# A change to a kernel

A Trainium2 kernel in raw Bass. Each change is traced through the code before it is run; then its result is given, and at the end why.

## The inputs

From the reference program:

~~~python
D_MODEL = 1024
BATCH = 1
SEQ = 512
DEPTH = 2
DEC_BATCH = 8
DEC_SEQ = 16
PAST_LEN = 128
CHUNK = 64
N_A = DEPTH // 2
N_B = DEPTH - N_A
GLA_HEADS = 4
GLA_DK = D_MODEL // 2 // GLA_HEADS
GLA_DV = D_MODEL // GLA_HEADS
GLA_RANK = 16
GLA_TAU = 16.0
GLA_BLOCK = 16
QK_W = GLA_HEADS * GLA_DK
V_W = GLA_HEADS * GLA_DV
GLA_IN = 2 * QK_W + 2 * V_W + GLA_RANK
ATT_HEADS = 16
ATT_KV_HEADS = 2
ATT_GROUP = ATT_HEADS // ATT_KV_HEADS
HEAD_DIM = D_MODEL // ATT_HEADS
KV_W = ATT_KV_HEADS * HEAD_DIM
WINDOW = 128
D_FF = 2816
CONV_W = 3
EPS = 1e-6
kernel_name = 'yoco_gla_swa_sink_convffn_stream_step'
_drawn_inputs = setup_inputs
def setup_inputs(seed: int = 0) -> dict:
    key = jax.random.key(seed)
    ks = jax.random.split(key, 32)
    f32 = jnp.float32
    def nrm(k, shape, scale=1.0):
        return jax.random.normal(k, shape, f32) * scale
    win_rows = min(WINDOW, PAST_LEN)
    return {
        'x_prompt': nrm(ks[0], (BATCH, SEQ, D_MODEL)),
        'x_sample': nrm(ks[1], (DEC_BATCH, DEC_SEQ, D_MODEL)),
        'state_gla': nrm(ks[2], (N_A, DEC_BATCH, GLA_HEADS, GLA_DK, GLA_DV)),
        'cache_k': nrm(ks[3], (DEC_BATCH, win_rows, ATT_KV_HEADS, HEAD_DIM)),
        'cache_v': nrm(ks[4], (DEC_BATCH, win_rows, ATT_KV_HEADS, HEAD_DIM)),
        'state_ffn_conv': nrm(ks[5], (DEPTH, DEC_BATCH, CONV_W - 1, 2 * D_FF)),
        'norm_mix': 1.0 + nrm(ks[6], (DEPTH, D_MODEL), 0.05),
        'norm_ffn': 1.0 + nrm(ks[7], (DEPTH, D_MODEL), 0.05),
        'norm_kv': 1.0 + nrm(ks[8], (D_MODEL,), 0.05),
        'norm_final': 1.0 + nrm(ks[9], (D_MODEL,), 0.05),
        'gla_w_in': nrm(ks[10], (N_A, D_MODEL, GLA_IN), D_MODEL ** -0.5),
        'gla_w_g2': nrm(ks[11], (N_A, GLA_RANK, QK_W), GLA_RANK ** -0.5),
        'gla_b_g2': nrm(ks[12], (N_A, QK_W), 0.1),
        'gla_g_onorm': 1.0 + nrm(ks[13], (N_A, GLA_DV), 0.05),
        'gla_w_out': nrm(ks[14], (N_A, V_W, D_MODEL), V_W ** -0.5),
        'w_kv': nrm(ks[15], (D_MODEL, 2 * KV_W), D_MODEL ** -0.5),
        'att_w_q': nrm(ks[16], (N_B, D_MODEL, ATT_HEADS * HEAD_DIM), D_MODEL ** -0.5),
        'att_sinks': nrm(ks[17], (N_B, ATT_HEADS), 1.0),
        'att_w_o': nrm(ks[18], (N_B, ATT_HEADS * HEAD_DIM, D_MODEL), (ATT_HEADS * HEAD_DIM) ** -0.5),
        'ffn_w_up': nrm(ks[19], (DEPTH, D_MODEL, 2 * D_FF), D_MODEL ** -0.5),
        'ffn_conv_w': nrm(ks[20], (DEPTH, CONV_W, 2 * D_FF), CONV_W ** -0.5),
        'ffn_conv_b': nrm(ks[21], (DEPTH, 2 * D_FF), 0.02),
        'ffn_w_down': nrm(ks[22], (DEPTH, D_FF, D_MODEL), D_FF ** -0.5),
    }
def setup_inputs(seed=0):
    import zlib
    import numpy as np
    out = dict(_drawn_inputs(seed))
    spreads = {}
    factors = {'att_sinks': 8.0, 'ffn_conv_b': 2.986}
    for name, (base, spread) in spreads.items():
        noise = np.random.default_rng([zlib.crc32(name.encode()), seed]).standard_normal(out[name].shape)
        drawn = base * np.exp(spread * noise) if base else spread * noise
        out[name] = __import__('jax').numpy.asarray(drawn.astype(out[name].dtype))
    for name, factor in factors.items():
        out[name] = (out[name] * factor).astype(out[name].dtype)
    return out
~~~

## The kernel

This version passes the check below. Parts that the changes do not touch are left out, as marked.

~~~python
from contextlib import ExitStack
import concourse.bass as bass
from concourse import mybir
ALU = mybir.AluOpType
ACT = mybir.ActivationFunctionType
AX = mybir.AxisListType
F32 = mybir.dt.float32
F32R = mybir.dt.float32r
BF16 = mybir.dt.bfloat16
D = 1024
SEQ = 512
NS, SL = 8, 16
T = SEQ + NS * SL
KT = D // 128
TT = T // 128
HALF = T // 2
# ... lines 17 to 21 left out
NIT = FT // 2
CW = SEQ + 2 + NS * (SL + 2)
CC = CW - 2
NH, HD, KVH, WIN, CH = 16, 64, 2, 128, 64
EPS = 1e-6
def build(nc, A, O):
    ctx = ExitStack()
    with ctx:
        top = [16512]
        def at(name, shape, dt, offset):
            return nc.alloc_sbuf_tensor_at(name, shape, dt, offset=offset)
# ... lines 33 to 45 left out
        def sem(name):
            return ctx.enter_context(nc.semaphore(name))
        x_area, xs_area = area(4 * KT * T), area(8 * KT * T)
        X = at("x_res", [128, KT, T], F32, x_area)
# ... lines 50 to 57 left out
        DH = at("d_hi", [128, 2, D], F32R, d_area)
        DL = at("d_lo", [128, 2, D], F32R, d_area + 8 * D)
        e_area = area(12 * KT * T)
        ident = sb("ident", [128, 128])
        ones = sb("ones", [128, 128])
        RB = sb("rstd_cols", [128, T])
        RT = sb("rstd_rows", [128, TT])
        ss_area = area(4 * T)
        SS = at("sum_sq", [128, T], F32, ss_area)
        NVEC = 54
        NW = sb("vectors", [128, NVEC])
        CWT = sb("conv_taps", [128, 4, 2 * FT])
# ... lines 70 to 77 left out
        SSH = sb("head_sq", [128, 20])
        RH = sb("head_rstd", [128, 20])
        EO = sb("even_odd", [128, 2])
# ... lines 81 to 85 left out
        NM = sb("neg_max", [128, 2, 4])
        SE = sb("sink_exp", [128, 2, 4])
        ES = sb("exp_sum", [128, 2, 4])
# ... lines 89 to 95 left out
        SQ = at("squares", [128, 2, T], F32, e_area + 12 * KT * T - 8 * T)
# ... lines 97 to 129 left out
        YHF = [at(f"gated_hi_last{j}", [128, T], F32R, fo[0] - size([128, 4, CC], F32) + 4 * CC * j) for j in range(2)]
        YLF = [at(f"gated_lo_last{j}", [128, T], F32R, fo[0] - size([128, 4, CC], F32) + 4 * CC * (2 + j)) for j in range(2)]
# ... lines 132 to 134 left out
        TLC = fb("tail_cols", [128, NIT, 4, 18])
        TLR = fb("tail_rows", [72, NIT, 128])
# ... lines 137 to 139 left out
        KCR = at("cache_k_rows", [128, NS, KVH, 2, HD], F32, e_area)
        P = at("probs", [128, 2, 4 * 3 * CH], F32, e_area)
        KTD = at("keys_cols", [128, KVH, SEQ], F32, e_area + 8192)
        VP = at("v_prompt", [128, TT - 1, KVH, HD], F32, e_area + 12288)
        QS = at("seq_queries", [128, NS, KVH, 4 * SL], F32, e_area + 14336)
        PTA = at("probs_cols_window", [128, 2, 512], F32, e_area + 18432)
        PTB = at("probs_cols_own", [128, 2, 512], F32, e_area + 22528)
        KCT = at("seq_keys_cols", [128, KVH, NS, WIN + SL], F32, e_area + 26624)
        QF = at("q_cols", [128, KT // 2, T // CH, 2, CH], F32, e_area + 35840)
        KD = at("keys_twice", [128, TT, KVH, 2, HD], F32, d_area)
        V4 = at("v_new_rows", [128, KVH, HD], F32, d_area + 5120)
# ... lines 151 to 158 stand in the diff
        s_const = sem("s_const")
        s_xin = [[sem(f"s_xin{t}_half{f}") for t in range(TT)] for f in range(2)]
        xsq_done = sem("xsq_done")
        s_raw = [sem("s_raw0"), sem("s_raw1")]
        s_draw = sem("s_draw")
        s_setup = sem("s_setup")
        full = sem("full")
        free = sem("free")
# ... lines 167 to 170 left out
        dlo = sem("dlo")
# ... lines 172 to 174 left out
        ss_done = sem("ss_done")
        rt_sq = sem("rt_sq")
        rstd = sem("rstd")
# ... lines 178 to 215 left out
        silu = sem("silu")
        y_done = sem("y_done")
        yh = sem("yh")
        yl = sem("yl")
        st_c = sem("st_c")
# ... lines 221 to 227 stand in the diff
        r_free = sem("r_free")
        v_free = sem("v_free")
        gated_r = sem("gated_r")
        s_out = sem("s_out")
        s_sink = sem("s_sink")
# ... lines 233 to 239 stand in the diff
        qz = sem("qz")
        a_sc = sem("a_sc")
        a_chain = sem("a_chain")
        a_sum = sem("a_sum")
        a_nm = sem("a_nm")
# ... lines 245 to 255 left out
        w_in = A["gla_w_in"][0]
# ... lines 257 to 259 left out
        pieces += [(A["gla_w_out"][0], 256 * n) for n in range(4)]
        later = {T_KV // 2: (A["w_kv"], 0)}
        later.update({T_AQ // 2 + n: (A["att_w_q"][0], 256 * n) for n in range(4)})
        later.update({T_AO // 2 + n: (A["att_w_o"][0], 256 * n) for n in range(4)})
        U_C, U_X, U_RS, U_GL, U_KQ, U_Z = 0, 1, 9, 10, 12, 20
        X_SLOTS, RS_SLOT, GL_SLOT = (2, 3, 0), 2, 1
        U_OT, U_WO = 24, 29
        FFN_UNITS = 6 + 12 * (NIT - 1) + 2 + KT
        U_KV = U_WO + KT + FFN_UNITS
        U_Q, U_KT, U_KC = U_KV + 4, U_KV + 8, U_KV + 10
        U_AO = U_KC + 6
        U_F = [U_WO + KT, U_AO + KT]
        U_Y = U_F[1] + FFN_UNITS
        XF = [KT, 4 * KT]
# ... lines 274 to 280 stand in the diff
        SC_B, TR_B, O_B, ST_B, VR_B = 2, 3, 5, (4, 6, 7), (0, 1)
        def group_end(n):
            if n < 0:
                return 2 * TT
            return min(2 * TT + (26 * (n + 1) + 7) // 15, GROUPS) if n < STEPS - TT else min(22 + n, GROUPS)
# ... lines 286 to 289 left out
        V_MIX, V_FFN, V_KV, V_FIN, V_ON, V_BG = 0, 16, 32, 40, 48, 50
        def unit(u, n=HALF):
# ... lines 292 to 296 left out
        def round_tile(act, n0, i=0, inc=1):
# ... lines 298 to 300 left out
            act.activation(WH[:, n0 % 4, :, :], WRAW[:, p0 % 2, :, half:half + 128],
                           ACT.Copy).then_inc(hi_done, inc)
# ... lines 303 to 308 left out
        def fm_tile(pe, n0, u0, i=0, wstep=4, ustep=4, fresh=None, release=False):
# ... lines 310 to 330 left out
        def tm_unit(pe, n0, u0, groups, i=0, fresh=None, release=False):
# ... lines 332 to 344 left out
        def stat_cols(pe, u, norm):
            pe.wait_ge(ss_done, (KT + 1) * norm)
# ... lines 347 to 352 left out
        def load_table(act, f):
            if tables[0]:
                act.wait_ge(s_table, tables[0])
            act.activation(TBL[:, :], eps[:, 0:1], f).then_inc(s_table, 1)
            tables[0] += 1
        def root_cols(act, u):
            act.wait_ge(full, u + 1)
            act.activation(halves(RB[:, :]), unit(u), ACT.Sqrt, bias=eps[:, 0:1], scale=1.0 / D).then_inc(rt_sq, 1)
# ... lines 361 to 363 left out
        SSF = sb("final_sums", [128, TT])
        TBL = sb("table_out", [128, 1])
        eps = EPSC = sb("eps", [128, 2])
        EV = sb("bands", [128, 4])
        assert top[0] <= 229344, top[0]
        def invert(v, count):
            v.wait_ge(rt_sq, count + 1)
            v.reciprocal(RB[:, :], RB[:, :]).then_inc(rstd, 1)
        def round_x(act, k, vec):
            act.activation(XH[:, k, :], X[:, k, :], ACT.Copy, scale=NW[:, vec + k:vec + k + 1]).then_inc(xh_done, 1)
        def rest_x(v, k, vec, base):
            v.wait_ge(xh_done, base + k + 1)
            v.scalar_tensor_tensor(out=XL[:, k, :], in0=X[:, k, :], scalar=NW[:, vec + k:vec + k + 1],
                                   in1=f32(XH[:, k, :]), op0=ALU.mult, op1=ALU.subtract).then_inc(xl_done, 1)
        def square_x(act, k, norm, k2=None, i=0):
            n = (KT + 1) * (norm - 1) + k
            if n:
                act.wait_ge(ss_done, n + 4 * i)
            x = X[:, k, :] if k2 is None else X[:, bass.ds(k2, 1), :].rearrange("p a t -> p (a t)")
            act.activation(SQ[:, k % 2, :], x, ACT.Square).then_inc(sq_done, 1)
# ... lines 384 to 405 left out
        def clear_sums(pool, norm):
            pool.wait_ge(full, STATS_READ[norm])
            pool.memset(SS[:, :], 0.0).then_inc(ss_done, 1)
        def add_squares(pool, k, norm, i=0):
            n = (KT + 1) * (norm - 1) + k
            pool.wait_ge(sq_done, KT * (norm - 1) + k + 1 + 4 * i)
            pool.wait_ge(ss_done, n + 1 + 4 * i)
            pool.tensor_tensor(SS[:, :], SS[:, :], SQ[:, k % 2, :], ALU.add).then_inc(ss_done, 1)
        def add_x(v, m, u0, i=0, ustep=12, inc=1):
            v.wait_ge(full, u0 + 1 + ustep * i)
            v.tensor_tensor(halves(X[:, m, :]), halves(X[:, m, :]), unit(u0), ALU.add).then_inc(free, inc)
        def fu(i0):
            return 0 if i0 == 0 else 6 + 12 * (i0 - 1)
        def fpos(first, last=False):
            if last:
                return [0, 1], list(range(4, 12)), [2, 3]
            return ([1, 3], None, [4, 5]) if first else ([0, 1], list(range(2, 10)), [10, 11])
        TAILS = (range(6), range(6, NIT))
        def ffn_pe(pe, L):
            t0, u0 = T_F[L], U_F[L]
            def up(js, us, base, i0, i, first):
                for j, u in zip(js, us):
                    fm_tile(pe, t0 + 4 * i0 + j, u0 + base + u, i, 4, 12, fresh=XLF[L] if first and j == 0 else None)
                    if first and j == 0:
                        stat_cols(pe, u0 + 2, NORM_F[L])
            def down(base, us, i0, i):
                for m, u in enumerate(us):
                    w = u0 + base + u
                    if m == 0:
                        pe.wait_ge(yl, 2 * (NIT * L + i0) + 2 + 2 * i)
                    pe.wait_ge(dlo, 4 * (NIT * L + i0) + m // 2 + 1 + 4 * i)
                    pe.wait_ge(free, w - 3 + 12 * i)
                    for k in range(2):
                        for a, (wt, y) in enumerate(((DH, YH), (DH, YL), (DL, YH))):
                            for f in range(2):
                                mm = pe.matmul(PS[:, 2 * (w % 4) + f, 0:HALF], wt[:, k, 128 * m:128 * m + 128],
# ... lines 442 to 464 stand in the diff
                b = fu(i0)
                up([0, 1], gu, b, i0, i, first)
                if final:
                    up([2, 3], vu, b, i0, i, first)
                if du:
                    down(b, du, i0 - 1, i)
                if not final:
                    up([2, 3], vu, b, i0, i, first)
            pe.wait_ge(s_str, 96 * (L + 1))
            pe.wait_ge(free, u0 - 3)
            for n in range(NIT):
                b = 2 * (u0 % 4) + n // 8
                pe.transpose(PS[:, b, 64 * (n % 8):64 * (n % 8) + 64], STR[:, n, :], ident[0:64, 0:64])
            for c in range(4):
                o = 64 * (NIT - 8) + 2 * FT * c
                mm = pe.transpose(PS[:, b, o:o + 2 * FT], CRAW[:, c, :], ident[0:2 * FT, 0:2 * FT])
            mm.then_inc(full, 1)
            step(0, 0, True)
# ... lines 483 to 497 stand in the diff
                w = u0 + u
                if first and j == 0:
                    invert(v, RC[NORM_F[L]])
                    v.wait_ge(rstd, RC[NORM_F[L]] + 1)
                    inc = 2
# ... lines 503 to 505 left out
                if j == 0 and not first:
                    v.wait_ge(tl_g, 2 * (NIT * L + i0) + 2 * i)
# ... lines 508 to 511 left out
                nb = SEQ - HALF
                v.tensor_tensor(UB[:, j, 2:2 + HALF], PS[:, b, 0:HALF], RB[:, 0:HALF], ALU.mult)
                v.tensor_tensor(UB[:, j, 2 + HALF:2 + SEQ], PS[:, b + 1, 0:nb], RB[:, HALF:SEQ], ALU.mult)
                v.tensor_tensor(UB[:, j, SEQ + 2:CW].rearrange("p (s c) -> p s c", s=NS)[:, :, 2:2 + SL],
                                PS[:, b + 1, nb:HALF].rearrange("p (s c) -> p s c", s=NS),
                                RB[:, SEQ:T].rearrange("p (s c) -> p s c", s=NS), ALU.mult).then_inc(free, inc)
            def tile_col(j, i0, i):
                return (FT if j >= 2 else 0) + j % 2 + 2 * i0 + 2 * i
            def conv_taps(j, i0, i):
# ... lines 521 to 523 left out
                v.scalar_tensor_tensor(out=CB[:, j, :], in0=UB[:, j, 1:1 + CC], scalar=CWT[:, 1, bass.ds(c, 1)],
                                       in1=CB[:, j, :], op0=ALU.mult, op1=ALU.add).then_inc(conv, 1)
                v.wait_ge(conv, 2 * n + 1 + 8 * i)
                v.scalar_tensor_tensor(out=CB[:, j, :], in0=UB[:, j, 2:2 + CC], scalar=CWT[:, 2, bass.ds(c, 1)],
                                       in1=CB[:, j, :], op0=ALU.mult, op1=ALU.add).then_inc(conv, 1)
            def gate(j, i0, i):
# ... lines 530 to 535 left out
                v.tensor_tensor(Y[:, j, SEQ:T].rearrange("p (s c) -> p s c", s=NS), a, b, ALU.mult).then_inc(y_done, 1)
            def rest_y(j, i0, i):
# ... lines 538 to 540 left out
                v.tensor_tensor(lo[:, :] if i0 == NIT - 1 else lo, Y[:, j, :], f32(hi[:, :] if i0 == NIT - 1 else hi),
                                ALU.subtract).then_inc(yl, 1)
            def rest_down(c, i0, i):
                v.wait_ge(dhi, 4 * (NIT * L + i0) + c + 1 + 4 * i)
                v.tensor_tensor(DL[:, :, 256 * c:256 * c + 256], DRAW[:, :, 256 * c:256 * c + 256],
                                f32(DH[:, :, 256 * c:256 * c + 256]), ALU.subtract).then_inc(dlo, 1)
# ... lines 547 to 565 left out
            def add_down(i0, i, du):
                for m, u in enumerate(du):
                    add_x(v, m, u0 + fu(i0) + u, i)
# ... lines 569 to 572 left out
            def step(i0, i):
                _, du, vu = fpos(False)
                gate_tiles(i0, i, False, True)
                add_down(i0, i, du)
                value_tiles(i0, i, vu, True, True)
            def first_step():
                gate_tiles(0, 0, True, True)
                for c in range(4):
                    rest_down(c, 0, 0)
                value_tiles(0, 0, fpos(True)[2], True, True)
            def last_step():
                _, du, vu = fpos(False, True)
# ... lines 585 to 590 stand in the diff
            v.tensor_copy(STC[:, 0:8, :].rearrange("p n c -> p (n c)"), PS[:, b, :])
            v.tensor_copy(STC[:, 8:NIT, :].rearrange("p n c -> p (n c)"), PS[:, b + 1, 0:64 * (NIT - 8)]).then_inc(st_c, 1)
            v.tensor_copy(CWT[:, :, :].rearrange("p c t -> p (c t)"),
                          PS[:, b + 1, 64 * (NIT - 8):64 * (NIT - 8) + 8 * FT]).then_inc(free, 1)
            v.wait_ge(st_c, L + 1)
            first_step()
            with v.Fori(0, NIT - 2) as i:
# ... lines 598 to 603 stand in the diff
                add_x(v, m, u0 + b + m)
                if 0 < m < 7 and nextvec is not None:
# ... lines 606 to 617 stand in the diff
                c = (FT if j >= 2 else 0) + j % 2 + 2 * i0 + 2 * i
                act.wait_ge(free, w + 1 + 12 * i)
                act.activation(CB[:, j, :], UB[:, j, 0:CC], ACT.Identity, scale=CWT[:, 0, bass.ds(c, 1)],
                               bias=CWT[:, 3, bass.ds(c, 1)]).then_inc(t0_done, 1)
            def do_silu(j, i0, i):
                act.wait_ge(conv, 8 * (NIT * L + i0) + 2 * j + 2 + 8 * i)
                act.activation(CB[:, j, :], CB[:, j, :], ACT.Silu).then_inc(silu, 1)
            def round_y(j, i0, i):
                act.wait_ge(y_done, 2 * (NIT * L + i0) + j + 1 + 2 * i)
                hi = YHF[j][:, :] if i0 == NIT - 1 else YH[:, j, :]
                act.activation(hi, Y[:, j, :], ACT.Copy).then_inc(yh, 1)
            def round_down(c, i0, i):
                act.activation(DH[:, :, 256 * c:256 * c + 256], DRAW[:, :, 256 * c:256 * c + 256],
                               ACT.Copy).then_inc(dhi, 1)
            def step(i0, i, first=False, ahead=True):
                final = i0 == NIT - 1
                gu, du, vu = fpos(first, final)
                b = fu(i0)
# ... lines 636 to 659 left out
                for c in range(4):
                    if c == 0:
                        act.wait_ge(s_draw, 16 * (n + 1) + 16 * i)
                    if du:
                        act.wait_ge(full, u0 + b + du[2 * c + 1] + 1 + 12 * i)
# ... lines 665 to 668 left out
            step(0, 0, True)
            with act.Fori(0, NIT - 2) as i:
                step(1, i)
            step(NIT - 1, 0, ahead=not last)
            b = fu(NIT - 1) + 12
# ... lines 674 to 680 stand in the diff
            def gather(jj, w, i0, i):
                pool.wait_ge(free, w + 1 + 12 * i)
                a = slice(2 * jj, 2 * jj + 2)
                to = TLC[:, bass.ds(i0 + i, 1), a, :].rearrange("p o a c -> p (o a) c")
                pool.tensor_tensor(to[:, :, 0:2], UB[:, a, SEQ:SEQ + 2],
                                   ones[:, 0:4].rearrange("p (a r) -> p a r", a=2), ALU.mult)
                pool.tensor_tensor(to[:, :, 2:18].rearrange("p a (s r) -> p a s r", s=NS),
                                   UB[:, a, SEQ + 2:CW].rearrange("p a (s c) -> p a s c", s=NS)[:, :, :, SL:SL + 2],
# ... lines 689 to 695 stand in the diff
            step(0, 0, True)
            with pool.Fori(0, NIT - 2) as i:
                step(1, i)
            step(NIT - 1, 0)
        def conv_loads(sp, L):
            for j in range(4):
                src = A["state_ffn_conv"][L].rearrange("s r (h n two c) -> (s r) h n two c", h=2, two=2, c=128)
                sp.dma_start(STR[16 * j:16 * j + 16, :, :], src[:, j // 2, :, j % 2, :]).then_inc(s_str, 16)
# ... lines 704 to 717 stand in the diff
                for q in range(2):
                    p0 = t0 // 2 + 2 * i0 + q
                    sp.wait_ge(lo_done, 2 * p0 - 2 + 4 * i)
                    src = A["ffn_w_up"][L].rearrange("(k p) n -> p k n", p=128)
                    sp.dma_start(WRAW[:, p0 % 2, :, :], src[:, :, bass.ds(q * DFF + 256 * i0 + 256 * i, 256)])\
                        .then_inc(s_raw[p0 % 2], 16)
                n = NIT * L + i0
                if n:
                    sp.wait_ge(dlo, 4 * n + 4 * i)
                sp.dma_start(DRAW[:, :, :], A["ffn_w_down"][L].rearrange("(t p) n -> p t n", p=128)
# ... lines 728 to 736 left out
        def att_sp(sp):
# ... lines 738 to 742 left out
            sp.wait_ge(s_tout, 128)
            for dup in range(2):
                for g in range(KVH):
                    sp.dma_start(KCR[:, :, g, dup, :], A["cache_k"][:, :, g, :].rearrange("s k d -> k s d")).then_inc(s_cache, 16)
            later_piece(sp, T_AQ // 2 + 2)
            sp.wait_ge(free, U_Q)
# ... lines 749 to 751 left out
            sp.dma_start(VC[:, :, :, :].rearrange("p s g d -> p s (g d)"),
                         A["cache_v"].rearrange("s k g d -> k s (g d)")).then_inc(s_vn, 16)
# ... lines 754 to 759 left out
            for s in range(NS):
                r = slice(SL * s, SL * s + SL)
                sp.dma_start(O["k_s"][s, WIN - SL:WIN], KD[r, TT - 1, :, 0, :]).then_inc(s_out, 16)
                sp.dma_start(O["v_s"][s, WIN - SL:WIN], V4[r, :, :]).then_inc(s_out, 16)
            sp.dma_start(O["k_p"][0], KD[:, TT - 2, :, 0, :]).then_inc(s_out, 16)
            sp.dma_start(O["v_p"][0], VP[:, TT - 2, :, :]).then_inc(s_out, 16)
# ... lines 766 to 780 left out
        def att_pe(pe):
            for j in range(2):
                tm_unit(pe, T_KV, U_KV + j, TMU[j], fresh=2 * KT if j == 0 else None)
            pe.wait_ge(ss_done, (KT + 1) * 2)
# ... lines 785 to 788 left out
            mm.then_inc(s_stat, 1)
# ... lines 790 to 792 left out
            mm.then_inc(s_stat, 1)
# ... lines 794 to 905 left out
            for n in range(1, NATT + 3):
                if n < NATT:
                    scores(n)
                if n == NATT + 1:
                    pe.wait_ge(lo_done, T_AO + 1)
                    pe.wait_ge(a_ex, NATT - 1)
                    pe.wait_ge(a_ol, 2 * HALF // CH)
# ... lines 913 to 959 left out
        def att_dve(v):
            v.wait_ge(rt_sq, RC[2] + 1)
            v.reciprocal(RT[:, :], RT[:, :]).then_inc(rstd, 1)
            v.wait_ge(rstd, RC[2] + 1)
            for j, groups in enumerate(TMU):
                u = U_KV + j
                v.wait_ge(full, u + 1)
                if j == 1:
                    v.wait_ge(rt_sq, RC[2] + 2)
# ... lines 969 to 981 left out
            v.wait_ge(s_tout, 128)
# ... lines 983 to 987 left out
            v.tensor_tensor(SKT[:, :], SKB[:, :], HB[:, :], ALU.mult).then_inc(sink_v, 1)
# ... lines 989 to 991 left out
            def maxima(n):
# ... lines 993 to 1004 left out
                v.tensor_reduce(m, sc, AX.X, ALU.max, negate=True).then_inc(a_chain, 1)
# ... lines 1006 to 1009 left out
            def normalise(n):
# ... lines 1011 to 1018 left out
                v.tensor_tensor(p, p, ES[:, b, :].rearrange("p (j k) -> p j k", k=1).to_broadcast([128, 4, w]), ALU.mult)                    .then_inc(a_p, 1)
# ... lines 1020 to 1031 left out
            v.reciprocal(RB[:, :], RB[:, :]).then_inc(rstd, 1)
            v.wait_ge(rstd, RC[2] + 2)
            for j in range(KT):
# ... lines 1035 to 1050 left out
                v.scalar_tensor_tensor(out=QF[:, j // 2, :, j % 2, :].rearrange("p (a c) q -> p a c q", a=2),
                                       in0=unit(u_q(j)).rearrange("p a (c q) -> p a c q", q=CH),
                                       scalar=HD ** -0.5, in1=RB[:, :].rearrange("p (a c q) -> p a c q", a=2, q=CH),
                                       op0=ALU.mult, op1=ALU.mult).then_inc(free, 1)
# ... lines 1055 to 1069 left out
        def att_act(act):
            load_table(act, ACT.Sqrt)
            act.wait_ge(s_stat, 1)
            act.activation(RT[:, :], PS[:, STAT_ROWS, 0:TT], ACT.Sqrt, bias=eps[:, 0:1], scale=1.0 / D).then_inc(rt_sq, 1)
            act.wait_ge(s_stat, 2)
            for f in range(2):
                mm = act.activation(RB[:, f * HALF:(f + 1) * HALF], PS[:, STAT_COLS + f, 0:HALF], ACT.Sqrt,
                                    bias=eps[:, 0:1], scale=1.0 / D)
            mm.then_inc(rt_sq, 1)
# ... lines 1079 to 1090 left out
            def exponentials(n):
# ... lines 1092 to 1096 left out
                for j in range(4):
                    c, y = (j % 2, j // 2) if n < NPR else (j // 2, j % 2)
                    act.activation(probs(n, w * j, w), PS[:, score_bank(n) + c, w * y:w * y + w], ACT.Exp,
                                   bias=NM[:, b, j:j + 1], accum_out=ES[:, b, j:j + 1])
                act.activation(SE[:, b, :], SE[:, b, :], ACT.Exp).then_inc(a_ex, 1)
            def to_sbuf(n):
# ... lines 1103 to 1106 left out
                if key_parts(n)[0]:
                    act.activation(PTA[:, b, :], PS[:, prob_bank(0), :], ACT.Copy).then_inc(a_pt, 1)
                else:
                    act.activation(PTB[:, b, 0:256], PS[:, prob_bank(1), 0:256], ACT.Copy).then_inc(a_pt, 1)
            def round_out(n):
                act.wait_ge(a_o, n + 1)
                i_, oh, _ = heads_out(n)
                act.activation(oh, i_, ACT.Copy).then_inc(a_oh, 1)
            act.wait_ge(full, U_KC + 2)
            for n in range(NATT + 4):
                if n >= 4:
                    round_out(n - 4)
                if 2 <= n < NATT + 2:
                    to_sbuf(n - 2)
                if n < NATT:
                    exponentials(n)
                if n == 2:
# ... lines 1124 to 1169 stand in the diff
        def vector_loads(act):
            vecs = ((0, A["norm_mix"].rearrange("l (k p) -> (l k) p", p=128)),
                    (16, A["norm_ffn"].rearrange("l (k p) -> (l k) p", p=128)),
                    (32, A["norm_kv"].rearrange("(k p) -> k p", p=128)),
                    (40, A["norm_final"].rearrange("(k p) -> k p", p=128)),
                    (48, A["gla_g_onorm"][0].rearrange("(k p) -> k p", p=128)),
                    (50, A["gla_b_g2"][0].rearrange("(k p) -> k p", p=128)))
            for r, v in vecs:
                act.dma_start(NRAW[r:r + v.shape[0], :], v).then_inc(s_const, 16)
        def front_sp(sp):
            xp = A["x_prompt"][0].rearrange("(t p) d -> p t d", p=128)
            xs = A["x_sample"].rearrange("s l d -> (s l) d")
            for f in range(2):
                c = slice(D // 2 * f, D // 2 * f + D // 2)
# ... lines 1184 to 1191 left out
            sp.dma_start(G2[0:RANK, :], A["gla_w_g2"][0]).then_inc(s_g2, 16)
            sp.wait_ge(free, U_X + KT)
            sp.dma_start(XSP, X[:, :, :]).then_inc(s_spill, 16)
# ... lines 1195 to 1199 left out
            def state_in(h):
                if h:
                    sp.wait_ge(s_sout, 16 * h)
                sp.dma_start(S0[:, :, :], A["state_gla"][0, :, h].rearrange("s p d -> p s d")).then_inc(s_s0, 16)
            def state_out(h):
                sp.wait_ge(st_done, 8 * h + 4)
                sp.dma_start(O["gla_s"][0, :, h].rearrange("s p d -> p s d"), S0[:, :, :]).then_inc(s_sout, 16)
            def last_state_out(h):
                sp.wait_ge(st_done, 8 * h + 8)
                sp.dma_start(O["gla_p"][0, 0, h], ST[:, :]).then_inc(s_pout, 16)
            p_vr = T_VR // 2
            for p in range(2, p_vr + 4):
                piece(p)
                if p == 2:
                    sp.dma_start(SKB[:, :], A["att_sinks"].to_broadcast([128, NH])).then_inc(s_sink, 16)
                    for o, c in (("k_s", "cache_k"), ("v_s", "cache_v")):
                        sp.dma_start(O[o][:, 0:WIN - SL], A[c][:, SL:WIN]).then_inc(s_out, 16)
# ... lines 1217 to 1230 left out
            sp.dma_start(X[:, :, :], XSP).then_inc(s_xback, 16)
# ... lines 1232 to 1236 left out
        def front_pool(pool):
            pool.memset(ident[:, :], 0.0).then_inc(s_setup, 1)
            pool.memset(ones[:, :], 1.0).then_inc(s_setup, 1)
# ... lines 1240 to 1271 left out
            for l, (v, ns, w) in enumerate(views):
                sup = w if l == 0 else 2 * w
                pool.affine_select(out=v, in_=v, compare_op=ALU.is_ge, fill=0.0, base=0,
                                   pattern=[[-sup, ns], [0, w]], channel_multiplier=1).then_inc(s_mask, 1)
# ... lines 1276 to 1279 left out
            for l, (v, ns, w) in list(enumerate(views))[1:]:
                pool.affine_select(out=v, in_=v, compare_op=ALU.is_ge, fill=0.0, base=w - 1,
                                   pattern=[[2 * w, ns], [0, w]], channel_multiplier=-1).then_inc(s_mask, 1)
# ... lines 1283 to 1300 left out
        def front_pe(pe):
            pe.wait_ge(s_setup, 7)
            pe.wait_ge(s_const, 16 * 6)
            pe.transpose(PS[:, 0, 0:NVEC], NRAW[:, :], ident[0:NVEC, 0:NVEC]).then_inc(full, 1)
# ... lines 1305 to 1324 left out
            for k in range(KT):
                if k + 3 < KT:
                    to_columns(k + 3)
                if k == KT - 1:
                    pe.wait_ge(free, U_X + 7)
                    pe.wait_ge(rstd, 2)
# ... lines 1331 to 1376 left out
        def front_dve(v):
            v.wait_ge(s_setup, 7)
            v.wait_ge(full, 1)
            v.tensor_copy(NW[:, :], PS[:, 0, 0:NVEC]).then_inc(free, 1)
            v.wait_ge(free, 1)
            for k in range(KT):
                x = x_columns(k)
                v.wait_ge(xh_done, k + 1)
                v.scalar_tensor_tensor(out=XL[:, k, :], in0=x, scalar=NW[:, V_MIX + k:V_MIX + k + 1],
                                       in1=f32(XH[:, k, :]), op0=ALU.mult, op1=ALU.subtract).then_inc(xl_done, 1)
                v.tensor_copy(X[:, k, :], x).then_inc(free, 1)
# ... lines 1388 to 1391 left out
                if k == 3:
                    v.tensor_reduce(EO[:, 0:1], EV[:, :], AX.X, ALU.add).then_inc(dve, 1)
                    v.wait_ge(dve, 1)
                    v.tensor_scalar(EO[:, 1:2], EO[:, 0:1], -1.0, 1.0, ALU.mult, ALU.add).then_inc(dve, 1)
                if k == 4:
                    v.wait_ge(xsq_done, 2 * TT)
                    v.tensor_tensor(RT[:, :], SSH[:, 0:TT], SSH[:, TT:2 * TT], ALU.add).then_inc(xsq_done, 1)
                    rest_tile(v, 2)
                if k == 5:
                    v.wait_ge(rt_sq, 1)
                    v.reciprocal(RT[:, :], RT[:, :]).then_inc(rstd, 1)
                    v.wait_ge(rstd, 1)
                    for t in range(TT):
                        mm = v.tensor_scalar(SS[:, 128 * t:128 * t + 128], ident[:, :], RT[:, t:t + 1], None, ALU.mult)
                    mm.then_inc(rstd, 1)
            rest_tile(v, 3)
            v.wait_ge(full, U_GL + 2)
            v.wait_ge(rt_sq, 2)
            v.tensor_tensor(halves(GLS[0:RANK, :]), PS[0:RANK, 2 * GL_SLOT:2 * GL_SLOT + 2, 0:HALF],
                            halves(RB[0:RANK, :]), ALU.mult).then_inc(free, 3)
# ... lines 1412 to 1492 left out
        def front_act(act):
            def squares(n):
# ... lines 1495 to 1498 left out
                act.activation(SQ[:, n % 2, 0:D // 2], XIN[:, t, D // 2 * f:D // 2 * f + D // 2], ACT.Square,
                               accum_out=SSH[:, n:n + 1]).then_inc(xsq_done, 1)
# ... lines 1501 to 1594 left out
        def gla_pe(pe):
            pe.wait_ge(s_mask, NMASK)
            def scores(n):
# ... lines 1598 to 1607 left out
                pe.transpose(PS[:, TR_B, 0:128], kr(s)[:, 128 * g:128 * g + 128], ident[:, :]).then_inc(tr_full, 1)
# ... lines 1609 to 1663 left out
        def gla_sums(v, h):
# ... lines 1665 to 1668 left out
            v.tensor_tensor_scan(B16[:, :], M16[:, :], LA[:, h, :], 0.0, ALU.mult, ALU.add).then_inc(cum, 1)
            v.tensor_tensor_scan(B128[:, :], M128[:, :], LA[:, h, :], 0.0, ALU.mult, ALU.add).then_inc(cum, 1)
# ... lines 1671 to 1681 left out
        def gla_operands(v, h):
# ... lines 1683 to 1685 left out
            v.tensor_tensor(qd(s), qd(s), QK[:, H + h, :], ALU.mult).then_inc(prep, 1)
# ... lines 1687 to 1701 left out
        def pool_kr(pool, h):
# ... lines 1703 to 1710 left out
            pool.tensor_tensor(kr(s)[:, SEQ:T].rearrange("p (s t) -> p s t", t=SL),
                               bs[:, :, SL - 1:SL].to_broadcast([128, NS, SL]), bs, ALU.subtract).then_inc(argk, 1)
        def pool_operands(pool, h):
# ... lines 1714 to 1716 left out
            pool.tensor_tensor(QI[:, s, :], QI[:, s, :], QK[:, H + h, 0:SEQ], ALU.mult).then_inc(prepp, 1)
# ... lines 1718 to 1733 left out
        def gla_exps(act, h):
# ... lines 1735 to 1751 left out
            act.activation(kr(s), kr(s), ACT.Exp, scale=c).then_inc(exps, 1)
        def gla_level_exps(act, h):
# ... lines 1754 to 1757 left out
            if s == 0:
                act.activation(LEV0[:, :, :], LEV0[:, :, :], ACT.Exp, scale=c).then_inc(expl, 1)
            else:
                act.activation(LEV1[:, :, :], LEV1[:, :, :], ACT.Exp, scale=c)
                act.activation(LEV1C[:, :], LEV1C[:, :], ACT.Exp, scale=c).then_inc(expl, 1)
        def gla_dve(v):
            def mask(n):
# ... lines 1765 to 1768 left out
                if g == TT - 1:
                    v.tensor_tensor(AT[:, n % 2, :], PS[:, SC_B, 0:128], MASK[:, 0, :], ALU.mult).then_inc(att, 1)
# ... lines 1771 to 1778 left out
            def after(n):
# ... lines 1780 to 1785 left out
                v.tensor_tensor(r, PS[:, O_B, 0:DV], r, ALU.mult).then_inc(og, 1)
                for x in range(4 if j == 0 else 1):
# ... lines 1788 to 1801 left out
                    else:
                        v.wait_ge(st_done, cnt)
                        v.scalar_tensor_tensor(out=ST[:, :], in0=ST[:, :], scalar=DEC[:, h % 2, j - 1:j],
                                               in1=PS[:, b, 0:DV], op0=ALU.mult, op1=ALU.add).then_inc(st_done, 1)
# ... lines 1806 to 1829 left out
        def gla_act(act):
            def keys(n):
# ... lines 1832 to 1834 left out
                if GO[n % TT] == TT - 1:
                    act.activation(KTK[:, 2 * (n % 2), :], PS[:, TR_B, 0:128], ACT.Copy, scale=EO[:, 0:1])
                    act.activation(KTK[:, 2 * (n % 2) + 1, :], PS[:, TR_B, 0:128], ACT.Copy,
                                   scale=EO[:, 1:2]).then_inc(kt_done, 1)
                else:
                    act.activation(KTK[:, 2 * (n % 2), :], PS[:, TR_B, 0:128], ACT.Copy).then_inc(kt_done, 1)
# ... lines 1841 to 1885 left out
        def _(pool):
            front_pool(pool)
            ffn_pool(pool, 0)
            clear_sums(pool, 2)
            for k in range(KT):
                add_squares(pool, k, 2)
            clear_sums(pool, 3)
            att_pool(pool)
            with pool.Fori(0, 2) as i:
# ... lines 1895 to 1900 stand in the diff
            ffn_act(act, 0, False, V_KV, 2)
            att_act(act)
            ffn_act(act, 1, True, None, None)
            final_act(act)
        @block.vector
        def _(v):
# ... lines 1907 to 1910 left out
            final_dve(v)
# ... lines 1912 to 1924 left out
def kernel(**inputs):
# ... lines 1926 to 1929 left out
    arrays, A, O = {}, {}, {}
    for name in INPUTS:
        a = np.ascontiguousarray(inputs[name])
        arrays[f"in_{name}_dram"] = a
        A[name] = nc.dram_tensor(f"in_{name}_dram", a.shape, mybir.dt.from_np(a.dtype), kind="ExternalInput").ap()
    for i, (name, shape) in enumerate(OUTPUTS):
        O[name] = nc.dram_tensor(f"out_{i}_dram", shape, F32, kind="ExternalOutput").ap()
# ... lines 1937 to 1939 left out
~~~

## The check

Each version is built for the chip and then run in the instruction-level simulator with its race detector on. The run must end, and the outputs must be finite and agree with the reference within bounds. A version can fail by a data race, a semaphore race, a deadlock, NaN or inf, wrong values, a read of memory that it has not written, or a refusal by the build. The simulator fills memory that was never written with NaN and refuses most reads of bytes that still belong to an earlier tile.

## Change 1, to the kernel above

~~~diff
--- before.py
+++ after.py
@@ -151,8 +151,7 @@
         VN = at("v_new", [SL, NS, KVH, HD], F32, d_area + 6144)
         VC = at("cache_v", [128, NS, KVH, HD], F32, DRAW_AREA)
         VS = at("v_shifted", [128, TT - 1, KVH, HD], F32, k_area)
-        NFB = at("norm_final_rows", [128, D], F32, xs_area + 4 * KT * T)
-        FSQ = at("final_squares", [128, D], F32, e_area + 12 * KT * T - 8 * T)
+        XN = at("x_normed", [128, KT, T], F32, xs_area + 4 * KT * T)
         YO = at("y_rows", [128, TT, D], F32, xs_area)
         PS = ctx.enter_context(nc.psum_tensor("ps", [128, 8, 512], F32))
         XSP = nc.dram_tensor("x_spill", [128, KT, T], F32, kind="Internal").ap()
@@ -221,7 +220,11 @@
         tl_g = sem("tl_g")
         s_str = sem("s_str")
         s_tout = sem("s_tout")
-        ysq = sem("ysq")
+        xn_done = sem("xn_done")
+        last_sq = sem("last_sq")
+        ss_part = sem("ss_part")
+        y_low = sem("y_low")
+        y_high = sem("y_high")
         s_stat = sem("s_stat")
         s_table = sem("s_table")
         vr_full = sem("vr_full")
@@ -233,7 +236,6 @@
         s_cache = sem("s_cache")
         s_vs = sem("s_vs")
         s_vn = sem("s_vn")
-        s_nfb = sem("s_nfb")
         s_y = sem("s_y")
         azero = sem("azero")
         sink_v = sem("sink_v")
@@ -274,7 +276,8 @@
         XLF = [KT, 4 * KT]
         NORM_F = [1, 3]
         RC = [0, 2, 3, 5, 6]
-        STATS_READ = [0, U_GL + 2, U_F[0] + 3, U_Q + 1]
+        STATS_READ = [0, U_GL + 2, U_F[0] + 3, U_Q + 1, U_F[1] + 3]
+        END_BANK, FIRST_BANK = 2 * ((U_Y - 1) % 4) + 1, 2 * ((U_Y - 2) % 4) + 1
         GO = [TT - 1] + list(range(TT - 1))
         STEPS = H * TT
         GROUPS = 2 * STEPS
@@ -442,23 +445,29 @@
                                                y[:, k, f * HALF:(f + 1) * HALF],
                                                start=(k == 0 and a == 0), stop=(k == 1 and a == 2))
                     mm.then_inc(full, 1)
+            def tails(u0):
+                pe.wait_ge(tl_g, 2 * NIT * (L + 1))
+                for q, ns in enumerate(TAILS):
+                    u = u0 + q
+                    pe.wait_ge(free, u - 3)
+                    for j, n in enumerate(ns):
+                        mm = pe.transpose(PS[0:72, 2 * (u % 4) + j // 4, 128 * (j % 4):128 * (j % 4) + 128],
+                                          TLC[:, n, :, :].rearrange("p a b -> p (a b)"), ident[:, :])
+                    mm.then_inc(full, 1)
             def last_down(base):
                 n = NIT * (L + 1)
-                for ms, k in ((range(4), 0), (range(4), 1), (range(4, 8), None)):
-                    for m in ms:
-                        w = u0 + base + m
-                        pe.wait_ge(yl, 2 * n - (1 if k == 0 else 0))
-                        if k != 1:
-                            pe.wait_ge(dlo, 4 * (n - 1) + m // 2 + 1)
-                            pe.wait_ge(free, w - 3)
-                        for kk in ([k] if k is not None else [0, 1]):
-                            for a, (wt, y) in enumerate(((DH, YHF), (DH, YLF), (DL, YHF))):
-                                for f in range(2):
-                                    mm = pe.matmul(PS[:, 2 * (w % 4) + f, 0:HALF], wt[:, kk, 128 * m:128 * m + 128],
-                                                   y[kk][:, f * HALF:(f + 1) * HALF],
-                                                   start=(kk == 0 and a == 0), stop=(kk == 1 and a == 2))
-                        if k != 0:
-                            mm.then_inc(full, 1)
+                for m in range(KT):
+                    w = u0 + base + m
+                    pe.wait_ge(yl, 2 * n)
+                    pe.wait_ge(dlo, 4 * (n - 1) + m // 2 + 1)
+                    pe.wait_ge(free, w - 3)
+                    for k in range(2):
+                        for a, (wt, y) in enumerate(((DH, YHF), (DH, YLF), (DL, YHF))):
+                            for f in range(2):
+                                mm = pe.matmul(PS[:, 2 * (w % 4) + f, 0:HALF], wt[:, k, 128 * m:128 * m + 128],
+                                               y[k][:, f * HALF:(f + 1) * HALF],
+                                               start=(k == 0 and a == 0), stop=(k == 1 and a == 2))
+                    mm.then_inc(full, 1)
             def step(i0, i, first=False):
                 final = i0 == NIT - 1
                 gu, du, vu = fpos(first, final)
@@ -483,15 +492,13 @@
             with pe.Fori(0, NIT - 2) as i:
                 step(1, i)
             step(NIT - 1, 0)
-            last_down(fu(NIT - 1) + 12)
-            pe.wait_ge(tl_g, 2 * NIT * (L + 1))
-            for q, ns in enumerate(TAILS):
-                u = u0 + FFN_UNITS - 2 + q
-                pe.wait_ge(free, u - 3)
-                for j, n in enumerate(ns):
-                    mm = pe.transpose(PS[0:72, 2 * (u % 4) + j // 4, 128 * (j % 4):128 * (j % 4) + 128],
-                                      TLC[:, n, :, :].rearrange("p a b -> p (a b)"), ident[:, :])
-                mm.then_inc(full, 1)
+            b = fu(NIT - 1) + 12
+            if L == 0:
+                last_down(b)
+                tails(u0 + b + KT)
+            else:
+                tails(u0 + b)
+                last_down(b + 2)
         def ffn_dve(v, L, last, nextvec, nextx):
             t0, u0 = T_F[L], U_F[L]
             def evac(j, u, i, i0, first):
@@ -585,6 +592,14 @@
                 gate_tiles(NIT - 1, 0, False, not last)
                 value_tiles(NIT - 1, 0, vu, not last, False)
                 add_down(NIT - 1, 0, du)
+            def copy_tails(u0):
+                for q, ns in enumerate(TAILS):
+                    u = u0 + q
+                    v.wait_ge(full, u + 1)
+                    o = TLR[:, ns[0]:ns[-1] + 1, :].rearrange("p n c -> p (n c)")
+                    v.tensor_copy(o[:, 0:512], PS[0:72, 2 * (u % 4), :])
+                    v.tensor_copy(o[:, 512:128 * len(ns)], PS[0:72, 2 * (u % 4) + 1, 0:128 * len(ns) - 512])\
+                        .then_inc(free, 1)
             v.memset(UB[:, :, 0:2], 0.0)
             v.wait_ge(full, u0 + 1)
             b = 2 * (u0 % 4)
@@ -598,6 +613,9 @@
                 step(1, i)
             last_step()
             b = fu(NIT - 1) + 12
+            if last:
+                copy_tails(u0 + b)
+                b += 2
             for m in range(8):
                 if m == 7 and nextvec is not None:
                     rest_x(v, 6, nextvec, nextx)
@@ -606,12 +624,8 @@
                     rest_x(v, m - 1, nextvec, nextx)
             if nextvec is not None:
                 rest_x(v, 7, nextvec, nextx)
-            for q, ns in enumerate(TAILS):
-                u = u0 + FFN_UNITS - 2 + q
-                v.wait_ge(full, u + 1)
-                o = TLR[:, ns[0]:ns[-1] + 1, :].rearrange("p n c -> p (n c)")
-                v.tensor_copy(o[:, 0:512], PS[0:72, 2 * (u % 4), :])
-                v.tensor_copy(o[:, 512:128 * len(ns)], PS[0:72, 2 * (u % 4) + 1, 0:128 * len(ns) - 512]).then_inc(free, 1)
+            if not last:
+                copy_tails(u0 + b + KT)
         def ffn_act(act, L, last, nextvec, nextnorm):
             t0, u0 = T_F[L], U_F[L]
             def tap0(j, i0, i, w):
@@ -674,7 +688,9 @@
             for m in range(8 if nextnorm is not None else 0):
                 act.wait_ge(free, u0 + b + m + 1)
                 round_x(act, m, nextvec)
-            for m in range(8 if nextnorm is not None else 0):
+                if m >= 5:
+                    square_x(act, m - 5, nextnorm)
+            for m in range(3, 8 if nextnorm is not None else 0):
                 square_x(act, m, nextnorm)
         def ffn_pool(pool, L):
             u0 = U_F[L]
@@ -689,7 +705,7 @@
                                    ones[:, 0:4 * NS].rearrange("p (a s r) -> p a s r", a=2, s=NS), ALU.mult)\
                     .then_inc(tl_g, 1)
             def step(i0, i, first=False):
-                gu, du, vu = fpos(first)
+                gu, du, vu = fpos(first, i0 == NIT - 1)
                 b = fu(i0)
                 gather(0, u0 + b + gu[1], i0, i)
                 gather(1, u0 + b + vu[1], i0, i)
@@ -704,14 +720,12 @@
             sp.dma_start(CRAW[:, 0:3, :], A["ffn_conv_w"][L].rearrange("c (t p) -> t c p", p=128)).then_inc(s_str, 16)
             sp.dma_start(CRAW[:, 3, :], A["ffn_conv_b"][L].rearrange("(t p) -> t p", p=128)).then_inc(s_str, 16)
         def tail_stores(sp, L):
-            sp.wait_ge(free, U_F[L] + FFN_UNITS)
+            sp.wait_ge(free, U_F[L] + FFN_UNITS - (KT if L else 0))
             for j in range(4):
-                tail_store(sp, L, j)
-        def tail_store(sp, L, j):
-            for o, r in ((O["conv_p"][L, 0], slice(18 * j, 18 * j + 2)),
-                         (O["conv_s"][L].rearrange("s r c -> (s r) c"), slice(18 * j + 2, 18 * j + 18))):
-                sp.dma_start(o.rearrange("r (h n two c) -> r h n two c", h=2, two=2, c=128)[:, j // 2, :, j % 2, :],
-                             TLR[r, :, :]).then_inc(s_tout, 16)
+                for o, r in ((O["conv_p"][L, 0], slice(18 * j, 18 * j + 2)),
+                             (O["conv_s"][L].rearrange("s r c -> (s r) c"), slice(18 * j + 2, 18 * j + 18))):
+                    sp.dma_start(o.rearrange("r (h n two c) -> r h n two c", h=2, two=2, c=128)[:, j // 2, :, j % 2, :],
+                                 TLR[r, :, :]).then_inc(s_tout, 16)
         def ffn_sp(sp, L):
             t0 = T_F[L]
             def step(i0, i):
@@ -1124,46 +1138,83 @@
                     round_tile(act, T_AQ + 4 + KT - 1)
             square_and_resplit(act, T_AO, U_AO, 3, V_FFN + KT)
         def final_pe(pe):
-            for t in range(TT):
+            def turn(t, ks):
                 u = U_Y + t
-                pe.wait_ge(free, u - 3)
-                for k in range(KT):
+                for k in ks:
                     if t == 0:
-                        pe.wait_ge(free, U_Y - 2 - KT + k + 1)
+                        pe.wait_ge(xn_done, k + 1)
                     mm = pe.transpose(PS[:, 2 * (u % 4) + k // 4, 128 * (k % 4):128 * (k % 4) + 128],
-                                      X[:, k, 128 * t:128 * t + 128], ident[:, :])
-                mm.then_inc(full, 1)
+                                      XN[:, k, 128 * t:128 * t + 128], ident[:, :])
+                return mm
+            def sum_rows(src, bank, ts):
+                for t in ts:
+                    mm = pe.matmul(PS[:, bank, 400 + t:401 + t], src[:, 128 * t:128 * t + 128], ones[:, 0:1],
+                                   start=True, stop=True)
+                return mm.then_inc(s_stat, 1)
+            pe.wait_ge(free, U_Y - 3)
+            turn(0, range(KT - 1))
+            pe.wait_ge(free, U_Y - 2)
+            turn(1, range(KT - 1))
+            pe.wait_ge(ss_done, (KT + 1) * 3 + KT)
+            pe.wait_ge(free, U_Y)
+            sum_rows(SS, END_BANK, range(TT))
+            pe.wait_ge(last_sq, 1)
+            sum_rows(SQ[:, (KT - 1) % 2, :], FIRST_BANK, [0])
+            turn(0, [KT - 1]).then_inc(full, 1)
+            sum_rows(SQ[:, (KT - 1) % 2, :], END_BANK - 1, range(1, TT))
+            turn(1, [KT - 1]).then_inc(full, 1)
+            pe.wait_ge(rt_sq, RC[4] + 1)
+            turn(2, range(KT)).then_inc(full, 1)
+            pe.wait_ge(rt_sq, RC[4] + TT)
+            turn(3, range(KT)).then_inc(full, 1)
+            pe.wait_ge(y_low, 1)
+            pe.wait_ge(y_high, 1)
+            turn(4, range(KT)).then_inc(full, 1)
         def final_act(act):
             load_table(act, ACT.Sqrt)
+            for m in range(KT):
+                act.wait_ge(free, U_Y - KT + m + 1)
+                if m < KT - 1:
+                    square_x(act, m, 4)
+                act.activation(XN[:, m, :], X[:, m, :], ACT.Copy, scale=NW[:, V_FIN + m:V_FIN + m + 1]).then_inc(xn_done, 1)
+            act.wait_ge(s_stat, 3)
+            act.activation(SSF[:, :], PS[:, END_BANK, 400:400 + TT], ACT.Identity, bias=eps[:, 0:1],
+                           scale=1.0 / D).then_inc(ss_part, 1)
+            act.wait_ge(ss_part, 1)
+            def root(t):
+                act.wait_ge(s_stat, 4 if t == 0 else 5)
+                act.activation(RT[:, t:t + 1], PS[:, END_BANK - 1 if t else FIRST_BANK, 400 + t:401 + t], ACT.Sqrt, bias=SSF[:, t:t + 1],
+                               scale=1.0 / D).then_inc(rt_sq, 1)
+            def rows_low(t):
+                act.wait_ge(rstd, RC[4] + t + 1)
+                act.wait_ge(full, U_Y + t + 1)
+                act.activation(YO[:, t, 0:512], PS[:, 2 * ((U_Y + t) % 4), :], ACT.Copy,
+                               scale=RT[:, t:t + 1]).then_inc(y_low, 1)
+            root(0)
+            rows_low(0)
+            for t in range(1, TT):
+                root(t)
+            for t in range(1, TT):
+                rows_low(t)
+        def final_dve(v):
+            v.wait_ge(ss_done, (KT + 1) * 3 + KT - 1)
+            v.wait_ge(free, U_Y)
+            v.tensor_tensor(SQ[:, (KT - 1) % 2, :], X[:, KT - 1, :], X[:, KT - 1, :], ALU.mult).then_inc(last_sq, 1)
             for t in range(TT):
-                u = U_Y + t
-                act.wait_ge(full, u + 1)
-                if t:
-                    act.wait_ge(ysq, t)
-                act.activation(FSQ[:, :], rows_unit(u), ACT.Square, accum_out=SSF[:, t:t + 1]).then_inc(ysq, 1)
-                act.wait_ge(ysq, t + 1)
-                act.activation(RT[:, t:t + 1], SSF[:, t:t + 1], ACT.Sqrt, bias=eps[:, 0:1], scale=1.0 / D).then_inc(rt_sq, 1)
-        def rows_unit(u):
-            return PS[:, 2 * (u % 4):2 * (u % 4) + 2, :].rearrange("p b c -> p (b c)")
-        def final_dve(v):
-            v.wait_ge(s_nfb, 16)
-            for t in range(TT):
-                u = U_Y + t
                 v.wait_ge(rt_sq, RC[4] + t + 1)
                 v.reciprocal(RT[:, t:t + 1], RT[:, t:t + 1]).then_inc(rstd, 1)
                 v.wait_ge(rstd, RC[4] + t + 1)
-                v.scalar_tensor_tensor(out=YO[:, t, :], in0=rows_unit(u), scalar=RT[:, t:t + 1], in1=NFB[:, :],
-                                       op0=ALU.mult, op1=ALU.mult).then_inc(free, 1)
+                v.wait_ge(full, U_Y + t + 1)
+                v.tensor_scalar(YO[:, t, 512:D], PS[:, 2 * ((U_Y + t) % 4) + 1, :], RT[:, t:t + 1], None,
+                                ALU.mult).then_inc(y_high, 1)
         def final_sp(sp):
             yp = O["y_p"][0].rearrange("(t p) d -> p t d", p=128)
             ys = O["y_s"].rearrange("s l d -> (s l) d")
-            sp.wait_ge(full, U_F[1] + fu(NIT - 1) + 12)
-            sp.dma_start(NFB[:, :], A["norm_final"].rearrange("(o n) -> o n", o=1).to_broadcast([128, D])).then_inc(s_nfb, 16)
+            tail_stores(sp, 1)
             for t in range(TT):
-                sp.wait_ge(free, U_Y + t + 1)
+                sp.wait_ge(y_low, t + 1)
+                sp.wait_ge(y_high, t + 1)
                 sp.dma_start(yp[:, t, :] if t < TT - 1 else ys, YO[:, t, :]).then_inc(s_y, 16)
-                if t < 4:
-                    tail_store(sp, 1, t)
             sp.wait_ge(s_y, 16 * TT)
             sp.wait_ge(s_tout, 2 * 128)
             sp.wait_ge(s_out, 16 * N_OUT)
@@ -1895,6 +1946,9 @@
                 for k in range(4):
                     add_squares(pool, k, 3, i)
             ffn_pool(pool, 1)
+            clear_sums(pool, 4)
+            for k in range(KT - 1):
+                add_squares(pool, k, 4)
         @block.scalar
         def _(act):
             front_act(act)
~~~

### Trace

1. Diff in order.
 - Buffers: NFB and FSQ go; XN [128,8,640] F32 sits at xs_area + 4·KT·T.
 - Semaphores: ysq and s_nfb go; xn_done, last_sq, ss_part, y_low, y_high arrive.
 - STATS_READ gains `U_F[1] + 3`; END_BANK and FIRST_BANK appear.
 - ffn_pe: `tails` becomes a function; last_down uses plain order; layer 1 runs tails before last_down.
 - ffn_dve: copy_tails, placed to match.
 - ffn_act: squares 0..2 of the next norm move among the round_x calls.
 - ffn_pool: the last step uses `fpos(first, i0 == NIT - 1)`.
 - tail_stores waits KT units earlier for layer 1; tail_store is folded in.
 - final_pe/act/dve/sp are rewritten; pool gains clear_sums(4) and seven add_squares.

2. Numbers. FT = 22 and NIT = 11, so FFN_UNITS = 6+120+2+8 = 136 and fu(10) = 114. U_WO = 29, U_F[0] = 37, U_KV = 173, U_Q = 177, U_KC = 183, U_AO = 189, U_F[1] = 197, U_Y = 333. Layer 1: tails take units 323 and 324, downs 325..332. END_BANK = 2·(332%4)+1 = 1; FIRST_BANK = 2·(331%4)+1 = 7. Turns 0..4 take units 333..337: banks 2/3, 4/5, 6/7, 0/1, 2/3.

3. Unit order in layer 1. PE: `tails(u0 + b)` with b = 126, then `last_down(b + 2)`. DVE: copy_tails(u0+126), `b += 2`, add_x at 325+m. Both run 323..332, so the full and free counts agree. Layer 0 has 126..133 down and 134, 135 tails on both sides. Tail unit 323 waits free ≥ 320, so its bank predecessor 319 is freed. Down 325 waits free ≥ 322, freeing 321.

4. Could the tails in front of the downs deadlock? They need tl_g ≥ 44. The last pool step waits for free through units u0+115 and u0+117, since last fpos gives gu [0,1] and vu [2,3]. Value tile j=3 is unit u0+114+3, and DVE evacuates it before add_down, so UB is complete at that count. No cycle.

5. Layer 0 squares now start at m = 5, while downs 6 and 7 may still read YHF/YLF. Does SQ overlap them? SQ is the last 5120 bytes of e_area. YHF and YLF lie in the 10496 bytes that end at `fo[0]`, and TLC and TLR come afterwards from the same allocator. The printed lines leave out the start of fo; known FFN buffers ahead of SQ are consistent with ending below it. Old code already squared while tails read TLC and stores read TLR, so those are clear of SQ, and YHF lies below them. The square's ordering: square 0 waits ss_done 9, square 1 waits 10 (the clear), square 2 waits 11 (add 0). The pool clear follows ffn_pool(0), which depends on earlier free only. X[:,0..2] are final by then. Squares 3..7 follow by `range(3, 8 ...)`, so sq_done still totals eight.

6. Norm 4 counts. After norm 3, ss_done = 27 and sq_done = 24. Clear waits full ≥ 200, after the stat matmuls on unit 199 have read SS; it gives 28. Adds k = 0..6 wait sq_done 25..31 and give 29..35. PE waits 3·9+8 = 35: exact. Act square m waits 27+m: m = 2 needs 29, add 0, before reusing slot 0; m = 6 needs 33, add 4.

7. The seventh-index tile. DVE writes SQ slot 1 after ss_done ≥ 34, which is add 5, the last reader of slot 1; act never squares m = 7. `free ≥ U_Y` waits its own add_x of X[:,7]. PE reads the slot only after last_sq. Good.

8. XN aliasing. xs_area holds two regions of 20480 bytes; YO (5·1024·4 = 20480) fills the first, XN the second. The old split of x in that region is read by the up matmuls. Act writes XN[:,0] at free ≥ 326, so down 325 had finished on PE; the Trainium skill states matmuls complete in program order, so all up matmuls are done. PE waits xn_done k+1 in turn 0 before every first read; turn 1 reads only tiles already waited for, and its k = 7 comes after turn 0's k = 7. The norm weights come from NW columns 40..47, loaded at `(40, A["norm_final"]...)` and transposed at the front, so removing NFB loses nothing.

9. PSUM in the final. Turn 0 starts at free ≥ 330 (unit 329, banks 2/3, freed). Turn 1 starts at 331 (unit 330, banks 4/5). The sums start at free ≥ 333, so banks 0, 1 and 7 are idle. SS sums go to bank 1, columns 400..404; t = 0's last square to bank 7, column 400; t = 1..4 to bank 0, columns 401..404. Each matmul is a closed start/stop group; clearing bits leaves data, as the Trainium skill says, so clearing by the neighbours does no harm.

10. Does act read a bank PE is writing? SSF reads bank 1 after s_stat 3; attention gave exactly 2 before. Root 0 reads bank 7 after s_stat 4 while PE writes banks 3, 0 and 5. Turn 2 (6/7) waits rt_sq ≥ RC[4]+1 = 7, so root 0 is finished. Roots 1..4 read bank 0 after s_stat 5; turn 3 (0/1) waits rt_sq ≥ 11. Turn 4 (2/3) waits y_low ≥ 1 and y_high ≥ 1. For each t, act reads the even bank and DVE the odd one. No same-bank pair remains.

11. Deadlock walk. Turn 0 needs xn_done 7, hence free 332, which comes from downs PE already issued. Sums need ss_done 35, hence act square 6, also available. last_sq needs ss_done 34, which that covers, and DVE; root 0 needs s_stat 4; DVE inverts it; rows_low(0) needs full 334, issued after s_stat 4 without further waits on act. Roots 1..4 then need s_stat 5, issued likewise. Turn 3 needs the roots, and act issues these before rows_low(1). It closes.

12. Values. SSF = partial/D + eps, and RT = sqrt(last/D + SSF), inverted by DVE; ss_part orders the bias read. Output is transposed X·norm times RT: low half by act after rstd, high half by DVE. The rstd numbering keeps the index the old final used. SP waits both y_low and y_high at t+1.

13. Tail stores wait free ≥ 197+128 = 325, so units 323 and 324 are copied; 16 stores reach s_tout 256. TLR reuse by layer 1 is behind DVE's `v.wait_ge(s_tout, 128)`. Operands are legal: pool touches only SBUF, and scale and bias pointers match existing forms.

14. Forecast: no fault found. The riskiest access is DVE's write to SQ slot 1, closed by `v.wait_ge(ss_done, (KT + 1) * 3 + KT - 1)`; the left-out part of the FFN layout is the residual doubt. A pass is expected.

Verdict before the run: it passes the check (chance of passing: 86 in 100).

### Result

The version passed the check. It also gave the right result on a Trainium2 chip.

## Why change 1 passed

A near version failed with a data race:

~~~text
PsumBankConflict: PSUM bank conflict (core 0): Activation READ(ps) and the earlier PE WRITE(ps) both use PSUM bank 0, partitions 0-31, and nothing orders them: the earlier instruction is PE instruction #9737 and engine Activation is only synchronized with PE instructions through #9732.
Prior Instruction I-9814 :  PE Matmult out=[dt.float32@ps_set+404:[[4096, 128], [1, 1]]] in=[dt.float32@ones_59_set:[[128, 128], [1, 1]], dt.float32@squares_88_set+1152:[[1280, 128], [1, 128]]] start_tensor_calc=True stop_tensor_calc=True tile_size=(128, 128) tile_position=(0, 0)  update:S[s_stat]++1
[cut]
~~~

From that version to this one:

~~~diff
--- before.py
+++ after.py
@@ -278,5 +278,5 @@
         RC = [0, 2, 3, 5, 6]
         STATS_READ = [0, U_GL + 2, U_F[0] + 3, U_Q + 1, U_F[1] + 3]
-        END_BANK = 2 * ((U_Y - 1) % 4) + 1
+        END_BANK, FIRST_BANK = 2 * ((U_Y - 1) % 4) + 1, 2 * ((U_Y - 2) % 4) + 1
         GO = [TT - 1] + list(range(TT - 1))
         STEPS = H * TT
@@ -1160,8 +1160,9 @@
             sum_rows(SS, END_BANK, range(TT))
             pe.wait_ge(last_sq, 1)
-            sum_rows(SQ[:, (KT - 1) % 2, :], END_BANK - 1, [0])
+            sum_rows(SQ[:, (KT - 1) % 2, :], FIRST_BANK, [0])
             turn(0, [KT - 1]).then_inc(full, 1)
             sum_rows(SQ[:, (KT - 1) % 2, :], END_BANK - 1, range(1, TT))
             turn(1, [KT - 1]).then_inc(full, 1)
+            pe.wait_ge(rt_sq, RC[4] + 1)
             turn(2, range(KT)).then_inc(full, 1)
             pe.wait_ge(rt_sq, RC[4] + TT)
@@ -1183,5 +1184,5 @@
             def root(t):
                 act.wait_ge(s_stat, 4 if t == 0 else 5)
-                act.activation(RT[:, t:t + 1], PS[:, END_BANK - 1, 400 + t:401 + t], ACT.Sqrt, bias=SSF[:, t:t + 1],
+                act.activation(RT[:, t:t + 1], PS[:, END_BANK - 1 if t else FIRST_BANK, 400 + t:401 + t], ACT.Sqrt, bias=SSF[:, t:t + 1],
                                scale=1.0 / D).then_inc(rt_sq, 1)
             def rows_low(t):
~~~

The easiest place to break is the row sum of the last squares. It is split: token tile 0 in one `sum_rows`, tiles 1 to 4 in another, with `root(0)` on Activation reading the result of the first. `root(0)` waits only `s_stat` 4, so PE may already be issuing the second `sum_rows`.

This version puts tile 0 in `FIRST_BANK`, 2·(331%4)+1 = 7, and the others in `END_BANK - 1`, bank 0, so the read and the later writes use different banks. Bank 7 also belongs to unit 335, which `turn(2, ...)` fills; the added `pe.wait_ge(rt_sq, RC[4] + 1)` holds that until `root(0)` has read.

The near version had both sums in `END_BANK - 1`. Its message names an Activation read and a PE matmul on bank 0, partitions 0-31. That matmul writes `ps_set+404`, an element count, since the partition step of 4096 is 8·512 elements; it is column 404, tile 4, the last of the second sum, and its input is `squares` at offset 1152 = 640 + 512, slot 1, tile 4. The read is `root(0)`: Activation was synchronized only through #9732, before the second sum, and the later roots wait `s_stat` 5, the increment that the named matmul itself carries. The rule is in the message and in the Trainium skill's PSUM page: two engines may not share a bank and quadrant unordered, even at different columns.

The trace in hindsight. The forecast was right. Step 10 decided it: it set root 0 on bank 7 against PE's writes to banks 3, 0 and 5 and found the `rt_sq` 7 wait before turn 2. Step 9 gave the bank numbers, which recount correctly. One clause of step 11 is false: after `s_stat` 4 PE does wait on act again, since `turn(0, [KT - 1])` waits `xn_done` 8 before `full` 334. It does no harm, because act issues that copy before its own wait for `s_stat` 3. Step 5 rested on left-out lines for the position of `fo` and the place of SQ beside YHF and YLF; the pass settles that doubt for the checker, and the chip run gave right values. Step 10's count of two earlier `s_stat` increments also leans on partly left-out code, as do the rt_sq totals behind `RC[4]`.

To carry over. When a PSUM result is split so that another engine reads the first part while PE writes the rest, check that the parts lie in different banks, and that the next PE write to the reader's bank waits for that read.
